# A change to a kernel

A Trainium2 kernel in Tile. Each change is traced through the code before it is run; then its result is given, and at the end why.

## The inputs

From the reference program:

~~~python
D_MODEL = 2048
BATCH = 1
SEQ = 256
DEPTH = 1
N_MEM = 256
ATT_HEAD_DIM = 128
ATT_WIDTH = D_MODEL // 2
ATT_HEADS = ATT_WIDTH // ATT_HEAD_DIM
MOBA_BLOCK = 256
MOBA_TOPK = 3
Q_CHUNK = 64
SGU_WIDTH = D_MODEL // 2
SGU_CHUNK = 128
SGU_GROUP_DIM = 128
SGU_GROUPS = SGU_WIDTH // SGU_GROUP_DIM
MEM_HEADS = 4
MEM_WIDTH = D_MODEL // 2
MEM_HEAD_DIM = MEM_WIDTH // MEM_HEADS
N_BRANCH = 3
DN_ALPHA = (2 * DEPTH) ** 0.25
DN_BETA = (8 * DEPTH) ** -0.25
LN_EPS = 1e-5
IN_WIDTHS = (ATT_WIDTH, ATT_WIDTH, ATT_WIDTH, ATT_WIDTH,
             SGU_WIDTH, SGU_WIDTH, SGU_WIDTH,
             MEM_WIDTH, MEM_WIDTH,
             N_BRANCH * D_MODEL)
kernel_name = 'moba_gmlp_memxattn_gated_hybrid'
_first_inputs = setup_inputs
_narrow_inputs = setup_inputs
~~~

The reference program's inputs, by name, type and shape:

~~~text
x: float32 [1, 256, 2048]
mem: float32 [1, 256, 2048]
w_in: float32 [2048, 15360]
w_mem_k: float32 [2048, 1024]
w_mem_v: float32 [2048, 1024]
w_s: float32 [8, 128, 128]
b_s: float32 [8, 128]
ln_v_g: float32 [1024]
ln_v_b: float32 [1024]
w_branch_attn: float32 [1024, 2048]
w_branch_sgu: float32 [1024, 2048]
w_branch_mem: float32 [1024, 2048]
w_out: float32 [2048, 2048]
ln_g: float32 [2048]
ln_b: float32 [2048]
~~~

## The kernel

This version passes the check below.

~~~python
from contextlib import ExitStack
import concourse.bass as bass
import concourse.tile as tile
from concourse import mybir
from concourse.masks import make_identity
from concourse._compat import with_exitstack
F32 = mybir.dt.float32
F32R = mybir.dt.float32r
AF = mybir.ActivationFunctionType
ALU = mybir.AluOpType
AX = mybir.AxisListType
P = 128
D = 2048
S = 256
W = 1024
KT = D // P
NH = 8
MH = 4
ALPHA = 2.0 ** 0.25
EPS = 1e-5
MASKED = -3.0e38
@with_exitstack
def decoder_layer(ctx, tc, xT, memT, x_tok, w_vg, w_va, w_mv, w_ug, w_zg, w_za, w_qk, w_mk, w_zc,
                  w_qc, w_gate, w_br, w_o, w_sT, b_s, lnv_g, lnv_b, ln_g, ln_b, out):
    nc = tc.nc
    const = ctx.enter_context(tc.tile_pool(name="const", bufs=1))
    big = ctx.enter_context(tc.tile_pool(name="big", bufs=1))
    wts = ctx.enter_context(tc.tile_pool(name="wts", bufs=1))
    act = ctx.enter_context(tc.tile_pool(name="act", bufs=1))
    work = ctx.enter_context(tc.tile_pool(name="work", bufs=2))
    acc = ctx.enter_context(tc.tile_pool(name="acc", bufs=5, space=bass.MemoryType.PSUM))
    aux = ctx.enter_context(tc.tile_pool(name="aux", bufs=3, space=bass.MemoryType.PSUM))
    def split(hi, lo, v):
        nc.scalar.activation(hi, v, AF.Copy)
        nc.vector.tensor_tensor(lo, v, hi.bitcast(F32), op=ALU.subtract)
    AHEAD_LOAD, AHEAD_SPLIT = 3, 1
    chunks = []
    raw, parts = {}, {}
    ptr = {"load": 0, "split": 0}
    def load_chunk(i):
        t = wts.tile([P, 2, 1024], F32, tag="raw", name=f"raw{i}", bufs=3)
        raw[i] = t
        nc.sync.dma_start(t, chunks[i])
    def split_chunk(i):
        parts[i] = []
        for h in range(2):
            hi = wts.tile([P, 1024], F32R, tag="hi", name=f"hi{i}_{h}", bufs=4)
            lo = wts.tile([P, 1024], F32R, tag="lo", name=f"lo{i}_{h}", bufs=4)
            split(hi, lo, raw[i][:, h])
            parts[i].append((hi, lo))
        del raw[i]
    def feed(i):
        while ptr["load"] < min(len(chunks), i + AHEAD_LOAD + 1):
            load_chunk(ptr["load"])
            ptr["load"] += 1
        while ptr["split"] < min(len(chunks), i + AHEAD_SPLIT + 1):
            split_chunk(ptr["split"])
            ptr["split"] += 1
        return parts.pop(i)
    used = [0]
    def next_chunk():
        i = used[0]
        used[0] += 1
        return feed(i)
    for kp in range(8):
        chunks.append(w_vg[kp])
    for w in (w_ug, w_zg):
        for j in range(8):
            chunks.append(w[j])
    def gates_before(m):
        return range(3) if m == 0 else range(2 * m + 1, min(2 * m + 3, 16))
    def gate_chunks(b):
        for m in range(8):
            for n in gates_before(m):
                chunks.append(w_gate[b * 16 + n])
            chunks.append(w_br[b * 8 + m])
    gate_chunks(1)
    for kp in range(8):
        chunks.append(w_va[kp])
    for j in range(8):
        chunks.append(w_za[j])
    for j in range(16):
        chunks.append(w_qk[j])
    gate_chunks(0)
    for kp in range(8):
        chunks.append(w_mv[kp])
    for w in (w_mk, w_zc, w_qc):
        for j in range(8):
            chunks.append(w[j])
    gate_chunks(2)
    for j in range(16):
        chunks.append(w_o[j])
    chunks = [c.rearrange("p (h f) -> p h f", h=2) for c in chunks]
    pending = []
    def tick():
        for item in list(pending):
            item.pop(0)()
            if not item:
                pending.remove(item)
    def flush():
        while pending:
            tick()
    def new_acc(name):
        return acc.tile([P, 512], F32, tag="acc", name=name)
    def tokens_out(xhl, load_x, name):
        ps = [[new_acc(f"{name}{t}{n}") for n in range(2)] for t in range(2)]
        for kp in range(8):
            if load_x is not None:
                load_x(kp)
            halves = next_chunk()
            for kk in range(2):
                k = 2 * kp + kk
                hi, lo = halves[kk]
                for t in range(2):
                    xh = xhl[:, k, t * P:(t + 1) * P]
                    xl = xhl[:, k, S + t * P:S + (t + 1) * P]
                    for n in range(2):
                        nc.tensor.matmul(ps[t][n], xh, hi[:, n * 512:(n + 1) * 512], start=(k == 0), stop=False)
                    for n in range(2):
                        nc.tensor.matmul(ps[t][n], xh, lo[:, n * 512:(n + 1) * 512], start=False, stop=False)
                    for n in range(2):
                        nc.tensor.matmul(ps[t][n], xl, hi[:, n * 512:(n + 1) * 512], start=False,
                                         stop=(k == KT - 1))
        return ps
    def channels_mm(ps, xhl, k, hi, lo, first, last):
        nc.tensor.matmul(ps, hi, xhl[:, k, :], start=first, stop=False)
        nc.tensor.matmul(ps[:, S:2 * S], lo, xhl[:, k, 0:S], start=False, stop=last)
    def channels_out(xhl, name):
        halves = next_chunk()
        ps = new_acc(name)
        for k in range(KT):
            hi, lo = halves[k // 8]
            c = (k % 8) * P
            channels_mm(ps, xhl, k, hi[:, c:c + P], lo[:, c:c + P], k == 0, k == KT - 1)
        return ps
    def joined(out_ap, ps):
        lo = work.tile([P, S], F32, tag="evlo", name="evlo", bufs=2)
        nc.scalar.activation(lo, ps[:, S:2 * S], AF.Copy)
        nc.vector.tensor_tensor(out_ap, ps[:, 0:S], lo, op=ALU.add)
    def load_split_act(srcT, hl):
        def go(kp):
            t = wts.tile([P, 2, S], F32, tag="xraw", name=f"xraw{kp}", bufs=3)
            nc.scalar.dma_start(t, srcT[:, 2 * kp:2 * kp + 2, :])
            split(hl[:, 2 * kp:2 * kp + 2, 0:S], hl[:, 2 * kp:2 * kp + 2, S:2 * S], t)
        return go
    def rstd_of(mv, n, name):
        v = work.tile([P, n], F32, tag="rs_v", name=f"{name}v")
        r = work.tile([P, n], F32, tag="rs_r", name=f"{name}r")
        t = work.tile([P, n], F32, tag="rs_t", name=f"{name}t")
        nc.vector.tensor_scalar(v, mv[:, :, 1], EPS, None, op0=ALU.add)
        nc.scalar.activation(r, v, AF.Sqrt)
        nc.vector.reciprocal(r, r)
        nc.vector.tensor_tensor(t, r, r, op=ALU.mult)
        nc.vector.tensor_tensor(t, t, v, op=ALU.mult)
        nc.vector.tensor_scalar(t, t, -0.5, 1.5, op0=ALU.mult, op1=ALU.add)
        nc.vector.tensor_tensor(r, r, t, op=ALU.mult)
        return r
    xhl = big.tile([P, KT, 2 * S], F32R, tag="hl", name="xhl", bufs=2)
    vps = tokens_out(xhl, load_split_act(xT, xhl), "vg")
    ident = const.tile([P, P], F32, name="ident")
    make_identity(nc, ident)
    mask = const.tile([P, 384], F32, name="mask")
    nc.gpsimd.memset(mask, 0.0)
    for c0 in (0, 256):
        nc.gpsimd.affine_select(out=mask[:, c0:c0 + P], in_=mask[:, c0:c0 + P], compare_op=ALU.is_ge,
                                fill=MASKED, base=0, pattern=[[-1, P]], channel_multiplier=1)
    lnv = big.tile([P, 2, W], F32, tag="macc", name="lnv")
    nc.gpsimd.dma_start(lnv[:, 0], lnv_g.partition_broadcast(P))
    nc.gpsimd.dma_start(lnv[:, 1], lnv_b.partition_broadcast(P))
    bsw = act.tile([P, 2, W], F32, tag="act8", name="bsw", bufs=3)
    nc.gpsimd.dma_start(bsw[:, 0], b_s.partition_broadcast(P))
    nc.gpsimd.dma_start(bsw[:, 1], w_sT)
    ws_m = bsw[:, 1].rearrange("p (g t) -> p g t", g=NH)
    nc.gpsimd.affine_select(out=ws_m, in_=ws_m, compare_op=ALU.is_ge,
                            fill=0.0, base=0, pattern=[[0, NH], [1, P]], channel_multiplier=-1)
    vg = act.tile([P, 2, W], F32, tag="act8", name="vg", bufs=3)
    vst = work.tile([P, 2, 2, 6], F32, tag="vst", name="vst")
    vmv = work.tile([P, 2, 2], F32, tag="vmv", name="vmv")
    for t in range(2):
        for n in range(2):
            nc.scalar.activation(vg[:, t, n * 512:(n + 1) * 512], vps[t][n], AF.Gelu_apprx_tanh)
            nc.vector.bn_stats(vst[:, t, n], vg[:, t, n * 512:(n + 1) * 512])
        nc.vector.bn_aggr(vmv[:, t], vst[:, t].rearrange("p a b -> p (a b)"))
    vr = rstd_of(vmv, 2, "vg")
    for t in range(2):
        nc.vector.tensor_scalar(vg[:, t], vg[:, t], vmv[:, t, 0:1], vr[:, t:t + 1], op0=ALU.subtract, op1=ALU.mult)
        nc.vector.tensor_tensor(vg[:, t], vg[:, t], lnv[:, 0], op=ALU.mult)
        nc.vector.tensor_tensor(vg[:, t], vg[:, t], lnv[:, 1], op=ALU.add)
    gu = act.tile([P, NH, S], F32, tag="act8", name="gu", bufs=3)
    for j in range(8):
        ps = channels_out(xhl, f"u{j}")
        joined(gu[:, j], ps)
        nc.scalar.activation(gu[:, j], gu[:, j], AF.Gelu_apprx_tanh)
        tick()
    yhl = {}
    def new_y(b):
        yhl[b] = big.tile([P, NH, 2 * S], F32R, tag="y", name=f"yhl{b}")
    def put_y(b, j, y):
        split(yhl[b][:, j, 0:S], yhl[b][:, j, S:2 * S], y)
    new_y(1)
    def sgu_mix(j, z):
        def go():
            ps = aux.tile([P, 2, P], F32, tag="aux", name=f"mix{j}")
            for c in range(2):
                nc.tensor.matmul(ps[:, c], vg[:, c, j * P:(j + 1) * P], ws_m[:, j], start=(c == 0), stop=(c == 1),
                                 skip_group_check=True)
            m = work.tile([P, 2, P], F32, tag="t256", name=f"m{j}", bufs=4)
            nc.vector.tensor_tensor(m, ps, bsw[:, 0, j * P:(j + 1) * P][:, None, :].to_broadcast([P, 2, P]),
                                    op=ALU.add)
            m2 = m.rearrange("p c t -> p (c t)")
            nc.vector.tensor_tensor(m2, m2, gu[:, j], op=ALU.mult)
            nc.vector.tensor_tensor(m2, m2, z, op=ALU.mult)
            put_y(1, j, m2)
        return go
    def silu_tile(xs, j, name, dst=None):
        ps = channels_out(xs, f"{name}{j}")
        z = work.tile([P, S], F32, tag="gate", name=f"{name}z{j}", bufs=4) if dst is None else dst
        joined(z, ps)
        nc.scalar.activation(z, z, AF.Silu)
        return z
    for j in range(8):
        z = silu_tile(xhl, j, "zg")
        tick()
        pending.append([sgu_mix(j, z)])
    macc = big.tile([P, KT, S], F32, tag="macc", name="macc")
    order = {1: 0, 0: 1, 2: 2}
    mhl = [None]
    def gated_branch(b):
        sg = {}
        for m in range(8):
            for n in gates_before(m):
                ps = channels_out(xhl, f"g{b}_{n}")
                g = work.tile([P, S], F32, tag="gate", name=f"sg{b}_{n}", bufs=4)
                joined(g, ps)
                nc.scalar.activation(g, g, AF.Sigmoid)
                sg[n] = g
                tick()
            halves = next_chunk()
            for i in range(2):
                n = 2 * m + i
                hi, lo = halves[i]
                ps = new_acc(f"b{b}_{n}")
                for k in range(8):
                    channels_mm(ps, yhl[b], k, hi[:, k * P:(k + 1) * P], lo[:, k * P:(k + 1) * P], k == 0, k == 7)
                br = work.tile([P, S], F32, tag="t256", name=f"br{b}_{n}", bufs=4)
                joined(br, ps)
                if order[b] == 0:
                    nc.vector.tensor_tensor(macc[:, n], br, sg[n], op=ALU.mult)
                else:
                    nc.vector.tensor_tensor(br, br, sg[n], op=ALU.mult)
                    nc.vector.tensor_tensor(macc[:, n], macc[:, n], br, op=ALU.add)
                if order[b] == 2:
                    split(mhl[0][:, n, 0:S], mhl[0][:, n, S:2 * S], macc[:, n])
    gated_branch(1)
    flush()
    vps = tokens_out(xhl, None, "va")
    va = act.tile([P, 2, W], F32, tag="act8", name="va", bufs=3)
    for t in range(2):
        for n in range(2):
            eng = nc.scalar if n else nc.vector
            dst = va[:, t, n * 512:(n + 1) * 512]
            if n:
                nc.scalar.activation(dst, vps[t][n], AF.Copy)
            else:
                nc.vector.tensor_copy(dst, vps[t][n])
    sza = act.tile([P, NH, S], F32, tag="act8", name="sza", bufs=3)
    for j in range(8):
        silu_tile(xhl, j, "za", sza[:, j])
        tick()
    new_y(0)
    SC = float(P) ** -0.5
    def moba_head(h, q, k):
        st = {}
        def scores():
            ps = aux.tile([P, 384], F32, tag="aux", name=f"s{h}")
            nc.tensor.matmul(ps[:, 0:P], q[:, 0:P], k[:, 0:P], start=True, stop=False, skip_group_check=True)
            nc.tensor.matmul(ps[:, P:384], q[:, P:S], k, start=False, stop=True, skip_group_check=True)
            p = work.tile([P, 384], F32, tag="prob", name=f"p{h}")
            nc.vector.scalar_tensor_tensor(p, ps, SC, mask, op0=ALU.mult, op1=ALU.add)
            mx = work.tile([P, 2], F32, tag="mx", name=f"mx{h}")
            sm = work.tile([P, 2], F32, tag="sm", name=f"sm{h}")
            for i, sl in enumerate((slice(0, P), slice(P, 384))):
                nc.vector.tensor_reduce(mx[:, i:i + 1], p[:, sl], axis=AX.X, op=ALU.max, negate=True)
            for i, sl in enumerate((slice(0, P), slice(P, 384))):
                nc.scalar.activation(p[:, sl], p[:, sl], AF.Exp, bias=mx[:, i:i + 1], scale=1.0,
                                     accum_out=sm[:, i:i + 1])
            nc.vector.reciprocal(sm, sm)
            for i, sl in enumerate((slice(0, P), slice(P, 384))):
                nc.vector.tensor_scalar(p[:, sl], p[:, sl], sm[:, i:i + 1], None, op0=ALU.mult)
            st["p"] = p
        def transposes():
            ps = aux.tile([P, 384], F32, tag="aux", name=f"pt{h}")
            for i in range(3):
                nc.tensor.transpose(ps[:, i * P:(i + 1) * P], st["p"][:, i * P:(i + 1) * P], ident)
            pt = work.tile([P, 384], F32, tag="probT", name=f"ptT{h}")
            nc.scalar.activation(pt, ps, AF.Copy)
            st["pt"] = pt
        def values():
            pt = st["pt"]
            ps = aux.tile([P, S], F32, tag="aux", name=f"o{h}")
            c = slice(h * P, (h + 1) * P)
            nc.tensor.matmul(ps, va[:, 0, c], pt[:, 0:S], start=True, stop=False)
            nc.tensor.matmul(ps[:, P:S], va[:, 1, c], pt[:, S:384], start=False, stop=True)
            y = work.tile([P, S], F32, tag="t256", name=f"ya{h}", bufs=4)
            nc.vector.tensor_tensor(y, ps, sza[:, h], op=ALU.mult)
            put_y(0, h, y)
        return [scores, transposes, values]
    for h in range(8):
        ps = channels_out(xhl, f"q{h}")
        q = work.tile([P, S], F32, tag="qk", name=f"qT{h}", bufs=4)
        joined(q, ps)
        tick()
        ps = channels_out(xhl, f"k{h}")
        k = work.tile([P, S], F32, tag="qk", name=f"kT{h}", bufs=4)
        joined(k, ps)
        tick()
        pending.append(moba_head(h, q, k))
    gated_branch(0)
    flush()
    memhl = big.tile([P, KT, 2 * S], F32R, tag="hl", name="memhl", bufs=2)
    vps = tokens_out(memhl, load_split_act(memT, memhl), "mv")
    mv = act.tile([P, 2, W], F32, tag="act8", name="mv", bufs=3)
    for t in range(2):
        nc.vector.tensor_copy(mv[:, t, 0:512], vps[t][0])
        nc.scalar.activation(mv[:, t, 512:1024], vps[t][1], AF.Copy)
    mk = act.tile([P, NH, S], F32, tag="act8", name="mk", bufs=3)
    for j in range(8):
        ps = channels_out(memhl, f"mk{j}")
        joined(mk[:, j], ps)
        tick()
    szc = act.tile([P, NH, S], F32, tag="act8", name="szc", bufs=3)
    for j in range(8):
        silu_tile(xhl, j, "zc", szc[:, j])
        tick()
    new_y(2)
    MSC = float(2 * P) ** -0.5
    def mem_head(h, q):
        st = {}
        def scores():
            ps = aux.tile([P, 2, S], F32, tag="aux", name=f"ms{h}")
            for t in range(2):
                for kk in range(2):
                    nc.tensor.matmul(ps[:, t], q[kk][:, t * P:(t + 1) * P], mk[:, 2 * h + kk],
                                     start=(t == 0 and kk == 0), stop=(t == 1 and kk == 1), skip_group_check=True)
            mx = work.tile([P, 2], F32, tag="mx", name=f"mmx{h}")
            sm = work.tile([P, 2], F32, tag="sm", name=f"msm{h}")
            nc.vector.tensor_reduce(mx, ps, axis=AX.X, op=ALU.max)
            nc.vector.tensor_scalar(mx, mx, -MSC, None, op0=ALU.mult)
            p = work.tile([P, 2, S], F32, tag="prob", name=f"mp{h}")
            for t in range(2):
                nc.scalar.activation(p[:, t], ps[:, t], AF.Exp, bias=mx[:, t:t + 1], scale=MSC,
                                     accum_out=sm[:, t:t + 1])
            nc.vector.reciprocal(sm, sm)
            for t in range(2):
                nc.vector.tensor_scalar(p[:, t], p[:, t], sm[:, t:t + 1], None, op0=ALU.mult)
            st["p"] = p
        def transposes():
            ps = aux.tile([P, 2, S], F32, tag="aux", name=f"mpt{h}")
            for mi in range(2):
                for t in range(2):
                    nc.tensor.transpose(ps[:, mi, t * P:(t + 1) * P], st["p"][:, t, mi * P:(mi + 1) * P], ident)
            pt = work.tile([P, 2, S], F32, tag="probT", name=f"mptT{h}")
            nc.scalar.activation(pt, ps, AF.Copy)
            st["pt"] = pt
        def values():
            pt = st["pt"]
            ps = aux.tile([P, 2, S], F32, tag="aux", name=f"mo{h}")
            for dt in range(2):
                c = slice((2 * h + dt) * P, (2 * h + dt + 1) * P)
                for mi in range(2):
                    nc.tensor.matmul(ps[:, dt], mv[:, mi, c], pt[:, mi], start=(dt == 0 and mi == 0),
                                     stop=(dt == 1 and mi == 1), skip_group_check=True)
            for dt in range(2):
                y = work.tile([P, S], F32, tag="t256", name=f"yc{h}_{dt}", bufs=4)
                nc.vector.tensor_tensor(y, ps[:, dt], szc[:, 2 * h + dt], op=ALU.mult)
                put_y(2, 2 * h + dt, y)
        return [scores, transposes, values]
    for h in range(MH):
        q = []
        for kk in range(2):
            ps = channels_out(xhl, f"qc{h}_{kk}")
            q.append(work.tile([P, S], F32, tag="qk", name=f"qc{h}_{kk}", bufs=4))
            joined(q[kk], ps)
            tick()
        pending.append(mem_head(h, q))
    mhl[0] = big.tile([P, KT, 2 * S], F32R, tag="hl", name="mhl", bufs=2)
    gated_branch(2)
    flush()
    xres = big.tile([P, 2, D], F32, tag="y", name="xres")
    nc.scalar.dma_start(xres, x_tok.rearrange("t p d -> p t d"))
    g_bc = act.tile([P, D], F32, tag="act8", name="g_bc", bufs=3)
    nc.scalar.dma_start(g_bc, ln_g.partition_broadcast(P))
    b_bc = act.tile([P, D], F32, tag="act8", name="b_bc", bufs=3)
    nc.scalar.dma_start(b_bc, ln_b.partition_broadcast(P))
    fst = work.tile([P, 2, 4, 6], F32, tag="fst", name="fst")
    for n in range(4):
        ps = [new_acc(f"o{n}_{t}") for t in range(2)]
        for kq in range(4):
            halves = next_chunk()
            for kk in range(4):
                k = 4 * kq + kk
                hi, lo = halves[kk // 2]
                c = slice((kk % 2) * 512, (kk % 2 + 1) * 512)
                for t in range(2):
                    mh = mhl[0][:, k, t * P:(t + 1) * P]
                    ml = mhl[0][:, k, S + t * P:S + (t + 1) * P]
                    nc.tensor.matmul(ps[t], mh, hi[:, c], start=(k == 0), stop=False)
                    nc.tensor.matmul(ps[t], mh, lo[:, c], start=False, stop=False)
                    nc.tensor.matmul(ps[t], ml, hi[:, c], start=False, stop=(k == KT - 1))
        for t in range(2):
            r = xres[:, t, n * 512:(n + 1) * 512]
            nc.vector.scalar_tensor_tensor(r, r, ALPHA, ps[t], op0=ALU.mult, op1=ALU.add)
            nc.vector.bn_stats(fst[:, t, n], r)
    for t in range(2):
        mv2 = work.tile([P, 1, 2], F32, tag="fmv", name=f"fmv{t}")
        nc.vector.bn_aggr(mv2[:, 0], fst[:, t].rearrange("p a b -> p (a b)"))
        rs = rstd_of(mv2, 1, f"f{t}")
        for n in range(4):
            c = slice(n * 512, (n + 1) * 512)
            r = xres[:, t, c]
            nc.vector.tensor_scalar(r, r, mv2[:, 0, 0:1], rs[:, 0:1], op0=ALU.subtract, op1=ALU.mult)
            nc.vector.tensor_tensor(r, r, g_bc[:, c], op=ALU.mult)
            nc.vector.tensor_tensor(r, r, b_bc[:, c], op=ALU.add)
            nc.sync.dma_start(out[t, :, c], r)
_ARGS = ['xT', 'memT', 'x_tok', 'w_vg', 'w_va', 'w_mv', 'w_ug', 'w_zg', 'w_za', 'w_qk', 'w_mk', 'w_zc',
         'w_qc', 'w_gate', 'w_br', 'w_o', 'w_sT', 'b_s', 'lnv_g', 'lnv_b', 'ln_g', 'ln_b']
def _layout(inputs):
    import numpy as np
    a = {n: np.asarray(v) for n, v in inputs.items()}
    def act_t(v):
        return v[0].T.reshape(KT, P, S).transpose(1, 0, 2)
    def stat(w):
        k, n = w.shape
        return w.reshape(k // P, P, n // P, P).transpose(2, 1, 0, 3).reshape(n // P, P, k)
    def mov(w):
        return w.reshape(8, 2, P, W).transpose(0, 2, 1, 3).reshape(8, P, 2 * W)
    w_in = a["w_in"]
    col = lambda i, n=W: w_in[:, i * W:i * W + n]
    q, k = stat(col(0)), stat(col(1))
    br = [a[n].reshape(8, P, 8, 2, P).transpose(2, 1, 3, 0, 4).reshape(8, P, 2 * W)
          for n in ("w_branch_attn", "w_branch_sgu", "w_branch_mem")]
    return {
        "xT": act_t(a["x"]),
        "memT": act_t(a["mem"]),
        "x_tok": a["x"].reshape(2, P, D),
        "w_vg": mov(col(5)),
        "w_va": mov(col(2)),
        "w_mv": mov(a["w_mem_v"]),
        "w_ug": stat(col(4)),
        "w_zg": stat(col(6)),
        "w_za": stat(col(3)),
        "w_qk": np.stack([q, k], 1).reshape(16, P, D),
        "w_mk": stat(a["w_mem_k"]),
        "w_zc": stat(col(8)),
        "w_qc": stat(col(7)),
        "w_gate": stat(w_in[:, 9 * W:]),
        "w_br": np.concatenate(br, 0),
        "w_o": a["w_out"].reshape(4, 4, P, 4, 512).transpose(3, 0, 2, 1, 4).reshape(16, P, D),
        "w_sT": a["w_s"].transpose(2, 0, 1).reshape(P, W),
        "b_s": a["b_s"].reshape(W),
        "lnv_g": a["ln_v_g"],
        "lnv_b": a["ln_v_b"],
        "ln_g": a["ln_g"],
        "ln_b": a["ln_b"],
    }
def kernel(**inputs):
    import numpy as _np
    import concourse.bacc as _bacc
    import concourse.tile as _tile
    from concourse import mybir as _mybir
    from concourse.bass_utils import run_bass_kernel_spmd as _run
    nc = _bacc.Bacc("TRN2", target_bir_lowering=False, num_devices=1)
    laid = _layout(inputs)
    arrays, args = {}, []
    for name in _ARGS:
        v = _np.ascontiguousarray(laid[name])
        arrays[f"in_{name}_dram"] = v
        args.append(nc.dram_tensor(f"in_{name}_dram", v.shape, _mybir.dt.from_np(v.dtype), kind="ExternalInput").ap())
    args.append(nc.dram_tensor("out_0_dram", (2, P, D), F32, kind="ExternalOutput").ap())
    with _tile.TileContext(nc) as tc:
        decoder_layer(tc, *args)
    r = _run(nc, [arrays], core_ids=[0])
    return _np.asarray(r.results[0]["out_0_dram"]).reshape(1, S, D)
~~~

## The check

Each version is built for the chip and then run in the instruction-level simulator with its race detector on. The run must end, and the outputs must be finite and agree with the reference within bounds. A version can fail by a data race, a semaphore race, a deadlock, NaN or inf, wrong values, a read of memory that it has not written, or a refusal by the build. The simulator fills memory that was never written with NaN and refuses most reads of bytes that still belong to an earlier tile. Tile gives a tile its slot at its first write; tiles of one tag take their slots in the order in which the code first writes them, while other ready work may be reordered; a deadlock over slots is found when the kernel is built. The race detector takes semaphore waits and drains, with what follows from them, as order. Queue order serves between TensorE's matmuls and transposes, except in the row-tile case below; on another engine it does not order a compute instruction's write after an earlier compute instruction's read, whatever the distance. It also counts as data races, when nothing orders them, two engines on one PSUM bank and 32-partition quadrant, reads included; two matmuls from different row tiles of one tiling mode into one bank and quadrant; and two Pool instructions in which different Q7 cores both read or both write the same 16 partitions, the cores being counted from each operand's start partition. A wait on an engine's compute instruction covers its earlier compute instructions. Most reads of SBUF or PSUM bytes last written under another tensor's name are refused, padding included.

## Change 1, to the kernel above

~~~diff
--- before.py
+++ after.py
@@ -36,23 +36,41 @@
     AHEAD_LOAD, AHEAD_SPLIT = 3, 1
     chunks = []
     raw, parts = {}, {}
+    act_src, act_raw = {}, []
     ptr = {"load": 0, "split": 0}
     def load_chunk(i):
+        if i in act_src:
+            src, kp = act_src[i]
+            xt = wts.tile([P, 2, S], F32, tag="xraw", name=f"xraw{i}", bufs=3)
+            act_raw.append(xt)
+            src = src[:, 2 * kp:2 * kp + 2, :]
         t = wts.tile([P, 2, 1024], F32, tag="raw", name=f"raw{i}", bufs=3)
         raw[i] = t
+        if i == 0:
+            for kk in range(2):
+                nc.sync.dma_start(xt[:, kk], src[:, kk])
+                for c in (slice(0, 512), slice(512, 1024)):
+                    nc.sync.dma_start(t[:, kk, c], chunks[i][:, kk, c])
+            return
+        if i in act_src:
+            nc.sync.dma_start(xt, src)
         nc.sync.dma_start(t, chunks[i])
     def split_chunk(i):
         parts[i] = []
         for h in range(2):
             hi = wts.tile([P, 1024], F32R, tag="hi", name=f"hi{i}_{h}", bufs=4)
             lo = wts.tile([P, 1024], F32R, tag="lo", name=f"lo{i}_{h}", bufs=4)
-            split(hi, lo, raw[i][:, h])
+            step = 512 if i == 0 else 1024
+            for c in range(0, 1024, step):
+                split(hi[:, c:c + step], lo[:, c:c + step], raw[i][:, h, c:c + step])
             parts[i].append((hi, lo))
         del raw[i]
-    def feed(i):
-        while ptr["load"] < min(len(chunks), i + AHEAD_LOAD + 1):
+    def load_ahead(i):
+        while ptr["load"] < min(len(chunks), i + 1):
             load_chunk(ptr["load"])
             ptr["load"] += 1
+    def feed(i):
+        load_ahead(i + AHEAD_LOAD)
         while ptr["split"] < min(len(chunks), i + AHEAD_SPLIT + 1):
             split_chunk(ptr["split"])
             ptr["split"] += 1
@@ -63,6 +81,7 @@
         used[0] += 1
         return feed(i)
     for kp in range(8):
+        act_src[len(chunks)] = (xT, kp)
         chunks.append(w_vg[kp])
     for w in (w_ug, w_zg):
         for j in range(8):
@@ -83,6 +102,7 @@
         chunks.append(w_qk[j])
     gate_chunks(0)
     for kp in range(8):
+        act_src[len(chunks)] = (memT, kp)
         chunks.append(w_mv[kp])
     for w in (w_mk, w_zc, w_qc):
         for j in range(8):
@@ -102,11 +122,12 @@
             tick()
     def new_acc(name):
         return acc.tile([P, 512], F32, tag="acc", name=name)
-    def tokens_out(xhl, load_x, name):
+    def tokens_out(xhl, prepare, name):
         ps = [[new_acc(f"{name}{t}{n}") for n in range(2)] for t in range(2)]
         for kp in range(8):
-            if load_x is not None:
-                load_x(kp)
+            if prepare is not None:
+                load_ahead(0)
+                prepare(kp)
             halves = next_chunk()
             for kk in range(2):
                 k = 2 * kp + kk
@@ -137,11 +158,13 @@
         lo = work.tile([P, S], F32, tag="evlo", name="evlo", bufs=2)
         nc.scalar.activation(lo, ps[:, S:2 * S], AF.Copy)
         nc.vector.tensor_tensor(out_ap, ps[:, 0:S], lo, op=ALU.add)
-    def load_split_act(srcT, hl):
+    def split_act(hl):
         def go(kp):
-            t = wts.tile([P, 2, S], F32, tag="xraw", name=f"xraw{kp}", bufs=3)
-            nc.scalar.dma_start(t, srcT[:, 2 * kp:2 * kp + 2, :])
-            split(hl[:, 2 * kp:2 * kp + 2, 0:S], hl[:, 2 * kp:2 * kp + 2, S:2 * S], t)
+            t = act_raw.pop(0)
+            step = 1 if used[0] == 0 else 2
+            for c in range(0, 2, step):
+                k = slice(2 * kp + c, 2 * kp + c + step)
+                split(hl[:, k, 0:S], hl[:, k, S:2 * S], t[:, c:c + step])
         return go
     def rstd_of(mv, n, name):
         v = work.tile([P, n], F32, tag="rs_v", name=f"{name}v")
@@ -156,7 +179,7 @@
         nc.vector.tensor_tensor(r, r, t, op=ALU.mult)
         return r
     xhl = big.tile([P, KT, 2 * S], F32R, tag="hl", name="xhl", bufs=2)
-    vps = tokens_out(xhl, load_split_act(xT, xhl), "vg")
+    vps = tokens_out(xhl, split_act(xhl), "vg")
     ident = const.tile([P, P], F32, name="ident")
     make_identity(nc, ident)
     mask = const.tile([P, 384], F32, name="mask")
@@ -318,7 +341,7 @@
     gated_branch(0)
     flush()
     memhl = big.tile([P, KT, 2 * S], F32R, tag="hl", name="memhl", bufs=2)
-    vps = tokens_out(memhl, load_split_act(memT, memhl), "mv")
+    vps = tokens_out(memhl, split_act(memhl), "mv")
     mv = act.tile([P, 2, W], F32, tag="act8", name="mv", bufs=3)
     for t in range(2):
         nc.vector.tensor_copy(mv[:, t, 0:512], vps[t][0])
@@ -477,7 +500,7 @@
         arrays[f"in_{name}_dram"] = v
         args.append(nc.dram_tensor(f"in_{name}_dram", v.shape, _mybir.dt.from_np(v.dtype), kind="ExternalInput").ap())
     args.append(nc.dram_tensor("out_0_dram", (2, P, D), F32, kind="ExternalOutput").ap())
-    with _tile.TileContext(nc) as tc:
+    with _tile.TileContext(nc, schedule_with_timeline_sim=True) as tc:
         decoder_layer(tc, *args)
     r = _run(nc, [arrays], core_ids=[0])
     return _np.asarray(r.results[0]["out_0_dram"]).reshape(1, S, D)
~~~

### Trace

1. The hunks, in order.
- `load_chunk`: adds `act_src` and `act_raw`. The `xraw` tile (tag "xraw", bufs=3, [P,2,256] F32) is now made here and loaded on `nc.sync`. Chunk 0 becomes six DMAs.
- `split_chunk`: chunk 0 is split in 512-column pieces (tags "hi", "lo", bufs=4).
- `load_ahead` is cut out of `feed`, with the same bound `i + AHEAD_LOAD + 1`.
- `act_src` gets the `w_vg` chunks with `xT` and the `w_mv` chunks with `memT`.
- `tokens_out`: `load_ahead(0)`, then `prepare(kp)`.
- `split_act` pops `act_raw` and writes `hl`. The `nc.scalar.dma_start` is gone.
- The two call sites are renamed.
- `TileContext` gets `schedule_with_timeline_sim=True`.

2. Chunk indices. `w_vg` 0-7, `w_ug` and `w_zg` 8-23. `gate_chunks` gives 3+2·6+1 = 16 gates (m=7: `range(15,16)`) plus 8 `w_br`, 24 in all: 24-47. `w_va` 48-55, `w_za` 56-63, `w_qk` 64-79, gates 80-103, `w_mv` 104-111. So `act_src` holds keys 0-7 and 104-111, with kp = 0..7 in each. The line that rearranges `chunks` keeps the indices.

3. Does `act_raw.pop(0)` return the right tile, and is the list ever empty? Code order for "vg":
- kp=0: `load_ahead(0)` loads chunk 0 (xraw0, raw0). `go(0)` pops xraw0. `feed(0)` loads 1, 2, 3 and splits 0, 1. List: [1,2,3].
- kp=1: `load_ahead(0)` does nothing, since `ptr["load"]`=4. Pop xraw1. `feed(1)` loads 4. List: [2,3,4].
- kp=4: pop xraw4, `feed(4)` loads 7. List: [5,6,7].
- kp=7: pop xraw7. `feed(7)` loads 10, which has no activation. List empty.
For "mv": `feed(101)`, `feed(102)`, `feed(103)` inside `gated_branch(0)` load 104, 105, 106. `go(0)` pops xraw104, which holds `memT[:, 0:2]`. `feed(104)` loads 107, `feed(108)` loads 111, `go(7)` pops xraw111. The "va" call has `prepare` None and pops nothing. Each pop matches its kp.

4. Shapes and coverage at chunk 0. `src` is `xT[:, 0:2, :]`, [128,2,256]. `xt[:, kk]` and `src[:, kk]` are both [128,256] with 1 KiB rows. `t[:, kk, c]` is [128,512] F32 on both sides. kk∈{0,1} times two column halves writes all of raw0, and both halves of xraw0 are written before the `return`. Every DMA is F32 to F32 with no cast, which the Trainium skill's page "DMA: Bandwidth & Descriptors" allows from the SP queue. In `split_chunk(0)`, c = 0 and 512 cover hi and lo [0:1024]. In `go(0)`, `used[0]` is 0, so step=1: k = 0:1 and 1:2, reading `t[:, 0:1]` and `t[:, 1:2]`. From kp=1 `used[0]` ≥ 1, step=2, k = 2kp:2kp+2 with `t[:, 0:2]`. At "mv" `used[0]`=104, so step 2 throughout. All 16 k rows of `xhl` and `memhl`, both halves, are written before the matmuls of that kp.

5. Can "xraw" run out of slots in a cycle? Live tiles by step 3:
- xraw0, 1, 2 take the three slots. xraw3 needs xraw0's, freed by the ScalarE copies and VectorE subtracts of `go(0)`, which stand before it in the code.
- xraw4 needs xraw1's: `go(1)` comes before `feed(1)`.
- xraw104 needs one of 5-7, all popped in "vg".
- xraw107 needs xraw104's: `prepare(0)` comes before `next_chunk()`.
The list never holds more than three tiles, equal to bufs=3. No xraw write waits on a release written later in the code.

6. The new dependence of the sync queue. xraw and raw loads now share it, so a blocked load holds the ones issued behind it. "raw" has bufs=3, and `feed(0)` writes raw3 before `split_chunk(0)` in code order, so raw3 waits for a release written later. Does anything that split 0 needs sit behind raw3? Sync order: six DMAs of chunk 0, xraw1, raw1, xraw2, raw2, xraw3, raw3. Split 0 needs raw0 and fresh hi and lo slots only. It runs, and raw3 follows. Next come xraw4 (needs `go(1)`, which reads xraw1, loaded ahead) and raw4 (needs split 1, in `feed(0)`). Generally `feed(i)` for i ≥ 1 loads raw(i+3), with raw(i+1) and raw(i+2) live and raw(i) split in `feed(i-1)`. The chain closes.

7. The memory phase, where xraw104-106 are held longest. They are loaded during the last trips of `gated_branch(0)` and read only after `flush()`. Their readers write `memhl`, tag "hl", bufs=2: `xhl` holds one slot and `memhl` takes the second, because `mhl` is first written later in `gated_branch(2)`. So `go(0)` is not blocked on a slot. xraw107 waits on `go(0)`. Behind it stands raw107, first needed by `split_chunk(107)` in `feed(106)`, well after. Ahead of `go(0)` on ScalarE and VectorE are split 104 (in `feed(103)`, raw104 already loaded) and the tail of the branch, which needs chunks ≤103. Nothing ahead of `go(0)` needs a DMA behind xraw107. If the scheduler moved raw107 ahead of xraw107, raw107 would need only split 104's release, which is independent of xraw107.

8. Ordering of the new accesses. Tile generates the semaphores from each tile's accesses. The four DMAs into raw0 and the two into xraw0 write disjoint bytes, so they need no mutual order. Each split reads a range written by a DMA that precedes it in the code on the same tile name: raw0 by `load_ahead(0)`, xraw by `act_raw.append(xt)` and the DMA in the same call. Slot reuse, such as xraw3 over xraw0, goes through the release of xraw0, which depends on both its ScalarE and its VectorE readers. The pieces `hi[:, 0:512]` and `hi[:, 512:1024]` are disjoint, and each subtract reads the piece its copy wrote, both inputs starting at partition 0. The removed ScalarE DMA takes with it its slot wait and completion increment, which move to the sync DMA. No hand-written semaphore exists.

9. PSUM and space. The matmul lines, `start` and `stop` flags and the "acc" tag are untouched: four accumulators of five slots. Names `xraw0..7` and `xraw104..111` are now distinct, and tag, shape and bufs are as before, so SBUF use does not grow. Splitting in pieces is elementwise and gives the same hi and lo values.

10. The lines that handle `schedule_with_timeline_sim` are not printed, and the Trainium skill does not say what it does. The verdict rests on the printed data flow, which in steps 5-7 has no cycle in code order or under the reordering tried.

11. Weighing. No index, shape, coverage or slot fault appears. The riskiest new access is the early write of xraw107 (and xraw3) into a three-slot tag that is full with prefetched tiles. It is closed by `prepare(kp)` standing before `halves = next_chunk()`, which frees a slot before the next load is written. The remaining risk is a slot deadlock or refusal under the new scheduling option, which no printed line shows. The version is expected to pass.

Verdict before the run: it passes the check (chance of passing: 85 in 100).

### Result

The version passed the check.

## Why change 1 passed

A near version deadlocked:

~~~text
DeadlockException: Deadlock detected!
Tile raw0_88 (needed by I-97, InstDMACopy from kernel.py::53) is waiting for a slot of tag 'raw' of pool 'wts' (bufs=3); all of that tag's slots are held by raw1_89, raw2_91, raw3_93.
If the tiles on a line above must be live at the same time, raise bufs= for their tag or give some of them another tag.
  line 490, in kernel: with _tile.TileContext(nc, schedule_with_timeline_sim=True) as tc:
~~~

From that version to this one (the hunks that bear on the fault; 6 others are left out):

~~~diff
--- before.py
+++ after.py
@@ -37,10 +37,23 @@
     chunks = []
     raw, parts = {}, {}
+    act_src, act_raw = {}, []
     ptr = {"load": 0, "split": 0}
     def load_chunk(i):
+        if i in act_src:
+            src, kp = act_src[i]
+            xt = wts.tile([P, 2, S], F32, tag="xraw", name=f"xraw{i}", bufs=3)
+            act_raw.append(xt)
+            src = src[:, 2 * kp:2 * kp + 2, :]
         t = wts.tile([P, 2, 1024], F32, tag="raw", name=f"raw{i}", bufs=3)
         raw[i] = t
-        if i > 0:
-            nc.sync.dma_start(t, chunks[i])
+        if i == 0:
+            for kk in range(2):
+                nc.sync.dma_start(xt[:, kk], src[:, kk])
+                for c in (slice(0, 512), slice(512, 1024)):
+                    nc.sync.dma_start(t[:, kk, c], chunks[i][:, kk, c])
+            return
+        if i in act_src:
+            nc.sync.dma_start(xt, src)
+        nc.sync.dma_start(t, chunks[i])
     def split_chunk(i):
         parts[i] = []
@@ -48,15 +61,15 @@
             hi = wts.tile([P, 1024], F32R, tag="hi", name=f"hi{i}_{h}", bufs=4)
             lo = wts.tile([P, 1024], F32R, tag="lo", name=f"lo{i}_{h}", bufs=4)
-            for c in range(0, 1024, 512 if i == 0 else 1024):
-                e = slice(c, c + (512 if i == 0 else 1024))
-                if i == 0:
-                    nc.sync.dma_start(raw[i][:, h, e], chunks[i][:, h, e])
-                split(hi[:, e], lo[:, e], raw[i][:, h, e])
+            step = 512 if i == 0 else 1024
+            for c in range(0, 1024, step):
+                split(hi[:, c:c + step], lo[:, c:c + step], raw[i][:, h, c:c + step])
             parts[i].append((hi, lo))
         del raw[i]
-    def feed(i):
-        while ptr["load"] < min(len(chunks), i + AHEAD_LOAD + 1):
+    def load_ahead(i):
+        while ptr["load"] < min(len(chunks), i + 1):
             load_chunk(ptr["load"])
             ptr["load"] += 1
+    def feed(i):
+        load_ahead(i + AHEAD_LOAD)
         while ptr["split"] < min(len(chunks), i + AHEAD_SPLIT + 1):
             split_chunk(ptr["split"])
~~~

The tight place is tag "raw". It has `bufs=3`, yet the first `feed` loads up to `AHEAD_LOAD` = 3, so four tiles, raw0 to raw3, are made before `split_chunk(0)`. One must wait. The deciding rule comes from the check's description: a tile gets its slot at its first write, and tiles of one tag are first written in code order.

Here the `if i == 0:` branch of `load_chunk` issues `nc.sync.dma_start(t[:, kk, c], chunks[i][:, kk, c])` before any later load. raw0, raw1 and raw2 take the slots and raw3 waits. Split 0 needs only raw0 and empty "hi" and "lo" slots, so it runs and frees raw0's slot.

The near version had `if i > 0:` around the load and wrote raw0 inside `split_chunk`, after raw1, raw2 and raw3. The message shows this: raw0_88 waits, and the slots are held by raw1_89, raw2_91 and raw3_93. It does not say why none is released. Likely, freeing raw1 needs split 1, whose "hi" tiles stand behind `hi0_0`, and `hi0_0` is copied from raw0.

The kernel before the change has the same four loads on three slots. There the unconditional `nc.sync.dma_start(t, chunks[i])` in `load_chunk` wrote raw0 first. The version has not been run on a chip.

The trace in hindsight. Step 6 decided it: it saw that raw3 waits on a release written later, and closed this because raw0's DMAs come first and split 0 needs nothing behind raw3. Step 10 left one thing open, the unprinted handling of `schedule_with_timeline_sim`. The pass settles that the option brings neither refusal nor slot deadlock here, and the near version deadlocked under the same option. Step 6 took the sync queue's order from code order, a guess that step 7 tested for one swap. Step 11 ranked "xraw" as the riskiest tag, while the near version failed on "raw".

To carry over. When a change moves or splits the first load of a prefetched tile whose tag has fewer slots than the lookahead makes tiles, list the first writes of that tag in code order. Check that the tile consumed first is written first, so that the one left waiting is the last.
